# A change to a kernel

A Trainium2 kernel in Tile. Each change is traced through the code before it is run; then its result is given, and at the end why.

## The inputs

From the reference program:

~~~python
D_MODEL = 1024
BATCH = 1
SEQ = 512
DEPTH = 2
POOL_WIDTH = D_MODEL // 4
POOL_WINDOWS = (2, 4, 8, 16)
POOL_GROUPS = len(POOL_WINDOWS)
POOL_GROUP_DIM = POOL_WIDTH // POOL_GROUPS
CONV_WIDTH = D_MODEL // 4
CONV_K = 3
HEAD_DIM = 64
ATTN_HEADS = 8
ATTN_WIDTH = ATTN_HEADS * HEAD_DIM
ROPE_DIM = HEAD_DIM // 4
ROPE_THETA = 500000.0
MOBA_BLOCK = 256
MOBA_TOPK = 3
Q_CHUNK = 32
N_BRANCH = 3
IN_WIDTH = POOL_WIDTH + 3 * CONV_WIDTH + 3 * ATTN_WIDTH + N_BRANCH * D_MODEL
D_FF = -(-8 * D_MODEL // (3 * 256)) * 256
EPS = 1e-6
NEG = -1e30
POS_OFFSET_MAX = 1024
kernel_name = "hybrid_pool_conv_moba_adaln_block"
_drawn_inputs = setup_inputs
def setup_inputs(seed: int = 0) -> dict:
    key = jax.random.key(seed)
    ks = jax.random.split(key, 24)
    L = DEPTH
    def nrm(k, shape, fan_in, gain=1.0):
        return gain * fan_in ** -0.5 * jax.random.normal(k, shape, jnp.float32)
    def gain_init(k, shape):
        return 1.0 + 0.1 * jax.random.normal(k, shape, jnp.float32)
    x = jax.random.normal(ks[0], (BATCH, SEQ, D_MODEL), jnp.float32)
    c = jax.random.normal(ks[1], (BATCH, D_MODEL), jnp.float32)
    positions = (jnp.arange(SEQ, dtype=jnp.int32)[None, :]
                 + jax.random.randint(ks[2], (BATCH, 1), 0, POS_OFFSET_MAX, dtype=jnp.int32))
    return {
        "x": x,
        "c": c,
        "positions": positions,
        "norm1_w": gain_init(ks[3], (L, D_MODEL)),
        "norm2_w": gain_init(ks[4], (L, D_MODEL)),
        "w_ada": nrm(ks[5], (L, D_MODEL, 6 * D_MODEL), D_MODEL, 0.5),
        "b_ada": 0.02 * jax.random.normal(ks[6], (L, 6 * D_MODEL), jnp.float32),
        "w_in": nrm(ks[7], (L, D_MODEL, IN_WIDTH), D_MODEL),
        "pool_w": nrm(ks[8], (L, POOL_GROUPS, POOL_GROUP_DIM, POOL_GROUP_DIM), POOL_GROUP_DIM),
        "pool_scale": gain_init(ks[9], (L, POOL_WIDTH)),
        "conv_w": nrm(ks[10], (L, CONV_K, CONV_WIDTH), CONV_K),
        "q_norm_w": gain_init(ks[11], (L, HEAD_DIM)),
        "k_norm_w": gain_init(ks[12], (L, HEAD_DIM)),
        "p_pool": nrm(ks[13], (L, POOL_WIDTH, D_MODEL), POOL_WIDTH),
        "p_conv": nrm(ks[14], (L, CONV_WIDTH, D_MODEL), CONV_WIDTH),
        "p_attn": nrm(ks[15], (L, ATTN_WIDTH, D_MODEL), ATTN_WIDTH),
        "w_out": nrm(ks[16], (L, D_MODEL, D_MODEL), D_MODEL),
        "w_gate": nrm(ks[17], (L, D_MODEL, D_FF), D_MODEL),
        "w_up": nrm(ks[18], (L, D_MODEL, D_FF), D_MODEL),
        "w_down": nrm(ks[19], (L, D_FF, D_MODEL), D_FF),
    }
def setup_inputs(seed=0):
    import zlib
    import numpy as np
    out = dict(_drawn_inputs(seed))
    spreads = {}
    factors = {'q_norm_w': 8.0, 'k_norm_w': 8.0}
    for name, (base, spread) in spreads.items():
        noise = np.random.default_rng([zlib.crc32(name.encode()), seed]).standard_normal(out[name].shape)
        drawn = base * np.exp(spread * noise) if base else spread * noise
        out[name] = __import__('jax').numpy.asarray(drawn.astype(out[name].dtype))
    for name, factor in factors.items():
        out[name] = (out[name] * factor).astype(out[name].dtype)
    return out
~~~

## The kernel

This version passes the check below. Parts that the changes do not touch are left out, as marked.

~~~python
import math
from collections import deque
from contextlib import ExitStack, nullcontext
import numpy as np
import concourse.bass as bass
import concourse.tile as tile
from concourse import mybir
from concourse._compat import with_exitstack
from concourse.masks import make_identity
F32 = mybir.dt.float32
F32R = mybir.dt.float32r
BF16 = mybir.dt.bfloat16
I32 = mybir.dt.int32
AF = mybir.ActivationFunctionType
ALU = mybir.AluOpType
AX = mybir.AxisListType
PSUM = bass.MemoryType.PSUM
P = 128
D = 1024
S = 512
L = 2
KT = D // P
HEADS = 8
HD = 64
PAIRS = HEADS // 2
TT = S // P
ROPE = HD // 4
HALF = ROPE // 2
THETA = 500000.0
WINDOWS = (2, 4, 8, 16)
NWIN = max(WINDOWS)
BLOCK = 256
DFF = 2816
NF = DFF // P
EPS = 1e-6
NEG = -1e30
SCALE = 1.0 / math.sqrt(HD)
C_BLOCKS = 8
FH = NF // 2
FA = 3
PARTS = ((3, 1, 1), (0, 0, 3), (0, 0, 2), (0, 0, 3))
SUMS_AHEAD = 4
DOTS = (8, 8, 2, 0)
RAW, BIG = 3, 46
C_N1, C_N2, C_ADA, C_PS, C_CW = 0, 8, 16, 64, 66
C_QK = 72
NCOL = 74
SH1, SC1, G1, SH2, SC2, G2 = range(6)
TWO_PI = 2.0 * math.pi
# ... lines 50 to 52 left out
ROUND = 1.5 * 2.0**23
PI_SAFE = 3.1415925
WARM = 9
# ... lines 56 to 59 left out
def hybrid_trunk(ctx, tc, xT, ws, ada, cols, pool_w, qk_w, crow, pos, con, out):
    nc = tc.nc
    V, A, T = nc.vector, nc.scalar, nc.tensor
    const = ctx.enter_context(tc.tile_pool(name="const", bufs=1))
    big = ctx.enter_context(tc.tile_pool(name="big", bufs=BIG))
    wp = ctx.enter_context(tc.tile_pool(name="wp", bufs=4))
    work = ctx.enter_context(tc.tile_pool(name="work", bufs=2))
    small = ctx.enter_context(tc.tile_pool(name="small", bufs=4))
    psum = ctx.enter_context(tc.tile_pool(name="psum", bufs=4, space=PSUM))
    uid = [0]
    def nm(s):
        uid[0] += 1
        return f"{s}{uid[0]}"
    def bigt(dt=F32R):
        return big.tile([P, S], dt, tag="big", name=nm("big"))
    def tmp():
        return work.tile([P, S], F32, tag="tmp", name=nm("tmp"), bufs=5)
    def ps_mm():
        return psum.tile([P, S], F32, tag="mm", name=nm("mm"), bufs=4)
    def ps_pair():
        return psum.tile([P, 2, S], F32, tag="pair", name=nm("pair"), bufs=2)
    def w4(shape, dt=F32):
        return work.tile(shape, dt, tag="w4", name=nm("w4"), bufs=6)
    def sm(shape, dt=F32, tag="sm", bufs=8):
        return small.tile(shape, dt, tag=tag, name=nm(tag), bufs=bufs)
    f32 = lambda ap: ap.bitcast(F32)
    TICK = 4 * S
# ... lines 87 to 90 left out
    def run_bulk(amount):
        credit[0] = min(credit[0] + amount, 4.0)
        while bulk and credit[0] >= 0:
            cost, fn = bulk.popleft()
            credit[0] -= cost
            fn()
    def flush_bulk():
        while bulk:
            bulk.popleft()[1]()
    def tick():
        for f in list(fibers):
            f[0] -= 1
            if f[0] <= 0:
                n = next(f[1], None)
                if n is None:
                    fibers.remove(f)
                else:
                    f[0] = n
        run_bulk(bulk_rate[0])
    def drain():
        while fibers:
            tick()
    def matmul(*a, **k):
        tc.keep_in_program_order(T.matmul(*a, **k))
    def pin(ins):
        return tc.keep_in_program_order(ins)
    def transpose(*a):
        tc.keep_in_program_order(T.transpose(*a))
    def mm3(o, lhs, rhs, start, stop, main=True, **more):
        matmul(o, lhs[0], rhs[0], start=start, stop=False, **more)
        matmul(o, lhs[0], rhs[1], start=False, stop=False, **more)
        matmul(o, lhs[1], rhs[0], start=False, stop=stop, **more)
        if main:
            clock[0] += o.shape[-1]
            if clock[0] >= TICK:
                clock[0] -= TICK
                tick()
    def cut(pair, *ix):
        return pair[0][ix], pair[1][ix]
    def table(func, after):
        A.activation(sm([P, 1], tag="tab", bufs=1), after, func)
    blank = const.tile([P, 1], F32, name="blank")
    V.memset(blank, 0.0)
    table(AF.Silu, blank)
    x = [const.tile([P, S], F32, name=f"x{k}") for k in range(KT)]
    colt = const.tile([P, L, NCOL], F32, name="colt")
    cont = const.tile([P, con.shape[1]], F32, name="cont")
    qkw = const.tile([P, L, 2, ROPE], F32, name="qkw")
    post = const.tile([P, TT], I32, name="post")
    csil = const.tile([P, D], F32, name="csil")
# ... lines 141 to 146 left out
    INVC = [cont[:, 4:4 + NWIN], cont[:, 4 + NWIN:4 + 2 * NWIN]]
    FREQ = cont[:, 4 + 2 * NWIN:4 + 2 * NWIN + HALF]
    ident = const.tile([P, P], F32, name="ident")
    make_identity(nc, ident)
    ones_r = const.tile([P, P], F32R, name="ones")
    ones = f32(ones_r)
    nc.gpsimd.memset(ones, 1.0)
    mask = const.tile([P, P], F32, name="mask")
    nc.gpsimd.memset(mask, 0.0)
    nc.gpsimd.affine_select(out=mask, in_=mask, compare_op=ALU.is_ge, fill=NEG,
                            base=0, pattern=[[-1, P]], channel_multiplier=1)
    epst = const.tile([P, 1], F32, name="epst")
# ... lines 159 to 161 left out
    for blocks in _plan():
        for i, b in enumerate(blocks):
            place[b] = (off, len(blocks), i)
        off += len(blocks) * P * P
    def runs(l, blocks):
        i = 0
        while i < len(blocks):
            off, n, at = place[blocks[i]]
            j = i + 1
            while j < len(blocks) and place[blocks[j]] == (off, n, at + j - i):
                j += 1
            src = ws[l, off:off + n * P * P].rearrange("(p f) -> p f", p=P)
            yield i, j - i, src[:, at * P:(at + j - i) * P]
            i = j
    def fetch(tile, l, blocks):
        for i, n, src in runs(l, blocks):
            nc.sync.dma_start(tile[:, i:i + n].rearrange("p b n -> p (b n)"), src)
    HK = KT // 2
    class Sums:
        def __init__(self, l, m, j):
            self.l, self.m, self.j = l, m, j
        def blocks(self, kk, jj):
            return [(self.m, kk * HK + c, self.j + jj) for c in range(HK)]
        def source(self, kk, jj):
            (_, n, src), = runs(self.l, self.blocks(kk, jj))
            return src
        def begin(self):
            self.s12, self.s43 = w4([P, 2, HK * P]), w4([P, 2, HK * P])
            targets = ((self.s12[:, 0], (1, 1)), (self.s43[:, 1], (0, 0)))
            for dst, _ in targets:
                nc.gpsimd.dma_start(dst, self.source(0, 1))
            for dst, other in targets:
                nc.gpsimd.dma_start(dst, self.source(*other), accum_op=ALU.add)
        def first(self):
            raw = rawt()
            fetch(raw, self.l, self.blocks(0, 0) + self.blocks(1, 0))
            flat = raw.rearrange("p (g b) n -> p g (b n)", g=2)
            pin(V.tensor_add(self.s12[:, 1], self.s12[:, 0], flat[:, 0]))
            pin(V.tensor_add(self.s43[:, 0], self.s12[:, 1], flat[:, 1]))
            return split_w(raw, C_BLOCKS)
        def sums(self, which):
            t = (self.s12, self.s43)[which]
            return split_w(t.rearrange("p g (b n) -> p (g b) n", n=P), C_BLOCKS)
    class GateUp:
        SUBS = 7
        def __init__(self, l, j):
            self.l, self.pair = l, [Sums(l, m, j) for m in ("gate", "up")]
        def begin(self):
            for s in self.pair:
                s.begin()
        def load(self, sub):
            if sub < 2:
                return self.pair[sub].first()
            if sub < 6:
                return self.pair[sub % 2].sums(sub // 2 - 1)
            raw = rawt()
            fetch(raw, self.l, self.pair[0].blocks(1, 1) + self.pair[1].blocks(1, 1))
            return split_w(raw, C_BLOCKS)
    def feed_forward():
        column = lambda m, n: [(m, k, n) for k in range(KT)]
        j0 = 0
        for along, single, pairs in PARTS:
            if along:
                yield from ([(m, k, j0 + j) for m in ("gate", "up") for j in range(along)] for k in range(KT))
            j = j0 + along
            for _ in range(single):
                yield from (column("gate", j), column("up", j))
                j += 1
            for _ in range(pairs):
                yield j
                j += 2
            down = [("down", k, n) for n in range(KT) for k in range(j0, j)]
            yield from (down[i:i + C_BLOCKS] for i in range(0, len(down), C_BLOCKS))
            j0 = j
    items = []
    for l in range(L):
        first_part = [b for b in _plan() if b[0][0] not in ("gate", "up", "down")]
        for blocks in first_part + list(feed_forward()):
            if isinstance(blocks, int):
# ... lines 241 to 244 left out
    at = [0, 0]
    loaded = deque()
    hold, dots_after, last_split, scaled = [None], [None], [None], [None]
    def rawt():
        return wp.tile([P, C_BLOCKS, P], F32, tag="raw", name=nm("raw"), bufs=RAW)
    def split_w(raw, n):
        hi = wp.tile([P, C_BLOCKS, P], F32R, tag="whi", name=nm("whi"), bufs=5)
        A.activation(hi[:, :n], raw[:, :n], AF.Copy)
        lo = wp.tile([P, C_BLOCKS, P], F32R, tag="wlo", name=nm("wlo"), bufs=5)
        with tc.issue_after(hold[0].ins) if hold[0] is not None else nullcontext():
            ins = V.tensor_sub(lo[:, :n], raw[:, :n], f32(hi)[:, :n])
        pin(ins)
        return hi, lo
    split_after, last_hi = [None], [None]
    fetch_after = [None]
    def load_w():
        while at[1] < min(at[0] + 1 + SUMS_AHEAD, len(items)):
            sums, sub = items[at[1]]
            if sums is not None and sub == 0:
                sums.begin()
            at[1] += 1
        sums, what = items[at[0]]
        at[0] += 1
        if sums is not None:
            return sums.load(what)
        l, blocks = what
        raw = rawt()
        with tc.issue_after(fetch_after[0].ins) if fetch_after[0] is not None else nullcontext():
            fetch(raw, l, blocks)
        with tc.issue_after(split_after[0].ins) if split_after[0] is not None else nullcontext():
            return split_w(raw, len(blocks))
    ahead_now = [4]
    def next_w(ahead=None):
        ahead = ahead_now[0] if ahead is None else ahead
        while at[0] < len(items) and len(loaded) <= ahead:
            loaded.append(load_w())
        return loaded.popleft()
    def wblk(w, b):
        return w[0][:, b, :], w[1][:, b, :]
    def wrow(w, b0):
        return (w[0][:, b0:b0 + 4, :].rearrange("p b n -> p (b n)"),
                w[1][:, b0:b0 + 4, :].rearrange("p b n -> p (b n)"))
    mod = [const.tile([P, 6, KT], F32, name=f"mod{l}") for l in range(L)]
    amod = [[const.tile([P, KT], F32, name=f"am{l}{i}") for i in range(2)] for l in range(L)]
    def fold_scale(l, i, j0, j1):
        part = SC1 if i == 0 else SC2
        nw = colt[:, l, (C_N1 if i == 0 else C_N2) + j0:(C_N1 if i == 0 else C_N2) + j1]
        V.scalar_tensor_tensor(amod[l][i][:, j0:j1], mod[l][:, part, j0:j1], 1.0, nw,
                               op0=ALU.add, op1=ALU.mult)
    def ada_dot(aw, l, part, j):
        return V.scalar_tensor_tensor(aw, aw, 1.0, csil, op0=ALU.mult, op1=ALU.mult,
                                      accum_out=mod[l][:, part, j:j + 1])
    def issued_after(ins):
        return tc.issue_after(ins.ins) if ins is not None else nullcontext()
    def ada_first_load(j, after=None, parts=(SC1, SH1)):
        tiles = {}
        for part in parts:
            tiles[part] = w4([P, D])
            with issued_after(after):
                nc.sync.dma_start(tiles[part], ada[0, part, j])
        return tiles
    first_dots = {}
    abias = const.tile([P, KT], F32, name="abias")
    minus = const.tile([P, KT], F32, name="minus")
    def ada_first(j, tiles, part):
        first_dots[j, part] = pin(ada_dot(tiles[part], 0, part, j))
        m = mod[0][:, part, j:j + 1]
        if part == SC1:
            ins = A.activation(amod[0][0][:, j:j + 1], m, AF.Identity, scale=minus[:, j:j + 1],
                               bias=abias[:, j:j + 1])
        else:
            ins = A.activation(m, m, AF.Identity, bias=colt[:, 0, C_ADA + part * KT + j:C_ADA + part * KT + j + 1])
        if j == 0:
            pin(ins)
    def ada_step(l, part, j, early):
        aw = wp.tile([P, D], F32, tag="raw", name=nm("raw"), bufs=RAW) if early else w4([P, D])
        nc.sync.dma_start(aw, ada[l, part, j])
        with tc.issue_after(dots_after[0].ins) if dots_after[0] is not None else nullcontext():
            ins = ada_dot(aw, l, part, j)
        pin(ins)
    def ada_end(l, part):
        m = mod[l][:, part]
        V.tensor_add(m, m, colt[:, l, C_ADA + part * KT:C_ADA + (part + 1) * KT])
        if part in (SC1, SC2):
            fold_scale(l, 0 if part == SC1 else 1, 0, KT)
        if part == G1:
            V.tensor_scalar(m, m, 0.5, None, op0=ALU.mult)
    def ada_tasks(l, parts, early=False):
        out = []
        for part in parts:
            for j in range(KT):
                out.append((1.2, lambda part=part, j=j: ada_step(l, part, j, early)))
            out.append((0.2, lambda part=part: ada_end(l, part)))
        return out
    cosc = const.tile([P, TT, ROPE], F32, name="cosc")
    sins = const.tile([P, TT, ROPE], F32, name="sins")
    def rotary():
        posf = const.tile([P, TT], F32, name="posf")
        pin(V.tensor_copy(posf, post))
        ang = const.tile([P, TT, HALF], F32, name="ang")
        pin(V.tensor_mul(ang, posf.unsqueeze(2).to_broadcast([P, TT, HALF]),
                     FREQ.unsqueeze(1).to_broadcast([P, TT, HALF])))
        for which in range(2):
            y = sm([P, TT, HALF], tag="rope", bufs=4)
            pin(V.tensor_scalar(y, ang, 1.0 / TWO_PI, 0.25 * which, op0=ALU.mult, op1=ALU.add))
            pin(V.tensor_scalar(y, y, ROUND, ROUND, op0=ALU.add, op1=ALU.subtract))
            r = sm([P, TT, HALF], tag="rope", bufs=4)
            pin(V.scalar_tensor_tensor(r, y, -RED1, ang, op0=ALU.mult, op1=ALU.add))
            pin(V.scalar_tensor_tensor(r, y, -RED2, r, op0=ALU.mult, op1=ALU.add))
            pin(V.scalar_tensor_tensor(r, y, -RED3, r, op0=ALU.mult, op1=ALU.add))
            pin(V.tensor_scalar(r, r, 0.5 * math.pi * which, PI_SAFE, op0=ALU.add, op1=ALU.min))
            pin(V.tensor_scalar(r, r, -PI_SAFE, None, op0=ALU.max))
            dst = (sins, cosc)[which]
            pin(A.activation(dst[:, :, :HALF], r, AF.Sin))
            pin(V.tensor_copy(dst[:, :, HALF:], dst[:, :, :HALF]))
    class Norm:
        def __init__(self, one=False):
            self.one = one
            self.low = []
            self.acc = bigt(F32)
            self.last = bigt(F32)
            self.sums = [(bigt(), bigt()) for _ in range(1 if one else 2)]
            self.rstd = bigt(F32)
            self.hi = [bigt() for _ in range(KT)]
            self.lo = [bigt() for _ in range(KT)]
        def add(self, k, lo, hi):
            if k == 0:
                A.activation(self.acc[:, lo:hi], x[k][:, lo:hi], AF.Square)
            elif k < KT - 1:
                sq = tmp()
                A.activation(sq[:, lo:hi], x[k][:, lo:hi], AF.Square)
                V.tensor_add(self.acc[:, lo:hi], self.acc[:, lo:hi], sq[:, lo:hi])
                if k == KT - 2 and not self.one:
                    self.split(0, self.acc[:, lo:hi], lo, hi)
            elif self.one:
                c = slice(lo, hi)
                pin(V.tensor_mul(self.last[:, c], x[k][:, c], x[k][:, c]))
                pin(V.tensor_add(self.acc[:, c], self.acc[:, c], self.last[:, c]))
                self.split(0, self.acc[:, c], lo, hi)
            else:
                c = slice(lo, hi)
                A.activation(self.sums[1][0][:, c], x[k][:, c], AF.Square)
                pin(V.tensor_mul(self.last[:, c], x[k][:, c], x[k][:, c]))
                pin(V.tensor_sub(self.sums[1][1][:, c], self.last[:, c], f32(self.sums[1][0])[:, c]))
        def split(self, i, src, lo, hi):
            c = slice(lo, hi)
            A.activation(self.sums[i][0][:, c], src, AF.Copy)
            V.tensor_sub(self.sums[i][1][:, c], src, f32(self.sums[i][0])[:, c])
        def stat(self, lo, hi, bank):
            parts = [t for s in self.sums for t in s]
            for n, t in enumerate(parts):
                matmul(bank[:, lo:hi], ones_r, t[:, lo:hi], start=(n == 0), stop=(n == len(parts) - 1))
            self.newton(lo, hi, bank)
        def newton(self, lo, hi, bank):
            n = hi - lo
            ss = bank[:, lo:hi]
            y, t = tmp(), tmp()
            A.activation(y[:, :n], ss, AF.Abs_reciprocal_sqrt, bias=epst, scale=1.0 / D)
            V.scalar_tensor_tensor(t[:, :n], ss, D * EPS, y[:, :n], op0=ALU.add, op1=ALU.mult)
            V.scalar_tensor_tensor(t[:, :n], t[:, :n], -0.5 / D, y[:, :n], op0=ALU.mult, op1=ALU.mult)
            V.scalar_tensor_tensor(self.rstd[:, lo:hi], t[:, :n], 1.5, y[:, :n],
                                   op0=ALU.add, op1=ALU.mult)
            self.y = y
        def apply(self, l, i, k, lo, hi):
            a = amod[l][i][:, k:k + 1]
            sh = mod[l][:, SH1 if i == 0 else SH2, k:k + 1]
            t = tmp()
            behind = self.low[-2] if lo > 0 and k == 2 else None
            with tc.issue_after(behind.ins) if behind is not None else nullcontext():
                ins = V.scalar_tensor_tensor(t[:, lo:hi], x[k][:, lo:hi], a, self.rstd[:, lo:hi],
                                             op0=ALU.mult, op1=ALU.mult)
            if k == 0:
                scaled[0] = ins
            A.activation(self.hi[k][:, lo:hi], t[:, lo:hi], AF.Identity, bias=sh)
            ins = V.scalar_tensor_tensor(self.lo[k][:, lo:hi], t[:, lo:hi], sh,
                                         f32(self.hi[k])[:, lo:hi], op0=ALU.add, op1=ALU.subtract)
            self.low.append(ins)
            if i == 1:
                A.activation(self.h[k][:, lo:hi], t[:, lo:hi], AF.Identity, bias=sh)
            return ins
        def first_scaled(self, k):
            self.t = tmp()
            pin(V.scalar_tensor_tensor(self.t, x[k], amod[0][0][:, k:k + 1], self.rstd,
                                       op0=ALU.mult, op1=ALU.mult))
        def first_hi(self, k):
            last_hi[0] = A.activation(self.hi[k], self.t, AF.Identity, bias=mod[0][:, SH1, k:k + 1])
        def first_lo(self, k):
            pin(V.scalar_tensor_tensor(self.lo[k], self.t, mod[0][:, SH1, k:k + 1], f32(self.hi[k]),
                                       op0=ALU.add, op1=ALU.subtract))
        def k(self, k):
            return self.hi[k], self.lo[k]
    def split_from(src, scale=None):
        hi, lo = bigt(), bigt()
        if scale is None:
            A.activation(hi, src, AF.Copy)
            last_split[0] = V.tensor_sub(lo, src, f32(hi))
        else:
            A.activation(hi, src, AF.Copy, scale=scale)
            V.scalar_tensor_tensor(lo, src, scale, f32(hi), op0=ALU.mult, op1=ALU.subtract)
        return hi, lo
    def second(nrm, l, i, bank):
        hold[0] = None
        nrm.stat(BLOCK, S, bank)
        for k, lo, hi in HALVES[3:]:
            nrm.apply(l, i, k, lo, hi)
        loaded.append(load_w())
        for k, lo, hi in REST:
            nrm.apply(l, i, k, lo, hi)
    HALVES = [(k, h * BLOCK, (h + 1) * BLOCK) for h in range(2) for k in range(3)]
    REST = [(k, 0, S) for k in range(3, KT)]
    def rsqrt_small(ss, shape, n):
        v, y, t = sm(shape, tag="rq", bufs=3), sm(shape, tag="rq", bufs=3), sm(shape, tag="rq", bufs=3)
        V.tensor_scalar(v, ss, 1.0 / n, EPS, op0=ALU.mult, op1=ALU.add)
        yi = y.bitcast(I32)
        V.tensor_scalar(yi, v.bitcast(I32), 1, None, op0=ALU.arith_shift_right)
        V.tensor_scalar(yi, yi, -1.0, float(0x5F3759DF), op0=ALU.mult, op1=ALU.add)
        for _ in range(4):
            V.tensor_mul(t, v, y)
            V.scalar_tensor_tensor(t, t, -0.5, y, op0=ALU.mult, op1=ALU.mult)
            V.scalar_tensor_tensor(y, t, 1.5, y, op0=ALU.add, op1=ALU.mult)
        return y
    def qk_evac(which, qk, ss, t, src):
        A.activation(qk[t][:, which], src.rearrange("p (h d) -> p h d", d=HD), AF.Copy)
        sq = tmp()
        A.activation(sq, src, AF.Square)
        V.tensor_reduce(ss[:, t, which, :], sq.rearrange("p (h d) -> p h d", d=HD), axis=AX.X, op=ALU.add)
    def rope_tables(l):
        wc, wsn = sm([P, TT, 2, ROPE], tag="rtab", bufs=2), sm([P, TT, 2, ROPE], tag="rtab", bufs=2)
        for o, src in ((wc, cosc), (wsn, sins)):
            V.tensor_mul(o, src.unsqueeze(2).to_broadcast([P, TT, 2, ROPE]),
                         qkw[:, l].unsqueeze(1).to_broadcast([P, TT, 2, ROPE]))
        return wc, wsn
    def rope(qk, t, wc, wsn):
        shape = [P, 2, HEADS, ROPE]
        r = tmp()
        rot = r[:, :2 * P].rearrange("p (w h d) -> p w h d", h=HEADS, d=ROPE)
        crs = r[:, 2 * P:].rearrange("p (w h d) -> p w h d", h=HEADS, d=ROPE)
        q = qk[t][:, :, :, 0:ROPE]
        V.tensor_mul(rot, q, wc[:, t].unsqueeze(2).to_broadcast(shape))
        V.tensor_mul(crs, q, wsn[:, t].unsqueeze(2).to_broadcast(shape))
        V.tensor_sub(q[:, :, :, 0:HALF], rot[:, :, :, 0:HALF], crs[:, :, :, HALF:ROPE])
        V.tensor_add(q[:, :, :, HALF:ROPE], rot[:, :, :, HALF:ROPE], crs[:, :, :, 0:HALF])
    def to_features(l, qk, which, hp):
        pt = ps_mm()
        for t in range(TT):
            transpose(pt[:, t * P:(t + 1) * P],
                      qk[t][:, which, 2 * hp:2 * hp + 2, :].rearrange("p h d -> p (h d)"), ident)
        return split_from(pt, scale=colt[:, l, C_QK + which:C_QK + which + 1])
    GAP = (2, 3, 3, 3)
    WAIT = (2, 3, 3, 2)
    first_two, last_one = {}, {}
    def unit(hp, i, q, k, v, y, nrq, prq):
        w = P * (i + 1)
        def scores(o, i, n):
            for z, (qa, ka) in enumerate(((0, 0), (0, 1), (1, 0))):
                for a in range(2):
                    r = slice(a * HD, (a + 1) * HD)
                    matmul(o[:, a], q[qa][r, i * P:(i + 1) * P], k[ka][r, :n], start=(z == 0), stop=(z == 2))
        if i == 0:
            s = first_two[hp] = ps_pair()
            for u in range(2):
                scores(s[:, :, u * BLOCK:(u + 1) * BLOCK], u, BLOCK)
            diag = s.rearrange("p a (g c) -> p a g c", c=P)[:, :, 0:TT:TT - 1]
            V.tensor_add(diag, diag, mask.unsqueeze(1).unsqueeze(1).to_broadcast([P, 2, 2, P]))
        elif i == 1:
            s = first_two.pop(hp)[:, :, BLOCK:]
        elif i == 2:
            s, last_one[hp] = ps_pair(), ps_pair()
            for u, o in ((2, s), (3, last_one[hp])):
                scores(o[:, :, :(u + 1) * P], u, (u + 1) * P)
        else:
            s = last_one.pop(hp)
        cell = lambda: sm([P, 2], tag="asm", bufs=16)
        nsc, sc = nrq[:, i, 2 * hp:2 * hp + 2], prq[:, i, 2 * hp:2 * hp + 2]
        m, nb, den = cell(), cell(), cell()
        pr = [tmp() for _ in range(2)]
        if w <= BLOCK:
            V.tensor_reduce(m, s[:, :, :w], axis=AX.X, op=ALU.max)
            V.tensor_mul(nb, m, nsc)
            for a in range(2):
                A.activation(pr[a][:, :w], s[:, a, :w], AF.Exp, bias=nb[:, a:a + 1],
                             scale=sc[:, a:a + 1], accum_out=den[:, a:a + 1])
        else:
            past, own, diag = s[:, :, :BLOCK], s[:, :, BLOCK:w], s[:, :, i * P:w]
            gs, under, mp, nbp, d2 = cell(), cell(), cell(), cell(), cell()
            V.tensor_reduce(gs, past, axis=AX.X, op=ALU.add)
            V.tensor_reduce(mp, past, axis=AX.X, op=ALU.max)
            V.tensor_mul(under, gs, sc)
            V.tensor_scalar(under, under, NEG * BLOCK * SCALE, None, op0=ALU.is_lt)
            V.tensor_add(diag, diag, mask.unsqueeze(1).to_broadcast([P, 2, P]))
            V.scalar_tensor_tensor(mp, under, NEG, mp, op0=ALU.mult, op1=ALU.add)
            V.tensor_reduce(m, own, axis=AX.X, op=ALU.max)
            V.tensor_max(m, m, mp)
            V.tensor_mul(nb, m, nsc)
            V.scalar_tensor_tensor(nbp, under, NEG, nb, op0=ALU.mult, op1=ALU.add)
            if i == TT - 1:
                yield 1
            for a in range(2):
                A.activation(pr[a][:, BLOCK:w], own[:, a], AF.Exp, bias=nb[:, a:a + 1],
                             scale=sc[:, a:a + 1], accum_out=den[:, a:a + 1])
            for a in range(2):
                A.activation(pr[a][:, :BLOCK], past[:, a], AF.Exp, bias=nbp[:, a:a + 1],
                             scale=sc[:, a:a + 1], accum_out=d2[:, a:a + 1])
            V.tensor_add(den, den, d2)
        V.reciprocal(den, den)
        for a in range(2):
            V.tensor_scalar(pr[a][:, :w], pr[a][:, :w], den[:, a:a + 1], None, op0=ALU.mult)
        yield WAIT[i]
        pt = [None] * 2
        for aa in ([0, 1],) if i < 2 else ([0], [1]):
            n = len(aa)
            tp = ps_mm().rearrange("p (j a q) -> p j a q", a=n, q=P)[:, :i + 1]
            for a in aa:
                for j in range(i + 1):
                    transpose(tp[:, j, a - aa[0], :], pr[a][:, j * P:(j + 1) * P], ident)
            both = w4([P, i + 1, n, 2, P], F32R)
            A.activation(both[:, :, :, 0], tp, AF.Copy)
            V.tensor_sub(both[:, :, :, 1], tp, f32(both)[:, :, :, 0])
            for a in aa:
                pt[a] = both[:, :, a - aa[0]]
        yield 2
        po = (s[:, 0] if i >= 2 else ps_mm()).rearrange("p (a h q) -> p a h q", a=2, h=2)
        for a in range(2):
            for j in range(i + 1):
                matmul(po[:, a].rearrange("p h q -> p (h q)"), v[hp // 2][j][:, hp % 2 * 2 + a].rearrange("p h d -> p (h d)"),
                       pt[a][:, j].rearrange("p h q -> p (h q)"), start=(j == 0), stop=(j == i))
        c = slice(i * P, (i + 1) * P)
        t = tmp()
        part, total = t[:HD, :2 * P].rearrange("p (a q) -> p a q", a=2), t[:, 2 * P:3 * P]
        A.activation(part, po[HD:, :, 0], AF.Copy)
        V.tensor_add(part, part, po[:HD, :, 1])
        for a in range(2):
            V.tensor_add(total[a * HD:(a + 1) * HD], part[:, a], po[:HD, a, 0])
        if i == 1:
            yield 1
        A.activation(y[0][:, c], total, AF.Copy)
        V.tensor_sub(y[1][:, c], total, f32(y[0])[:, c])
    def start(gen):
        n = next(gen, None)
        if n is not None:
            fibers.append([n, gen])
    def attention(l, qk, v, nrq, prq, y_attn):
        for hp in range(PAIRS):
            q = to_features(l, qk, 0, hp)
            yield 1
            k = to_features(l, qk, 1, hp)
            y = bigt(), bigt()
            y_attn.append(y)
            yield 2
            for i in range(TT):
                start(unit(hp, i, q, k, v, y, nrq, prq))
                if i < TT - 1:
                    yield GAP[i]
            yield 1
    scratch = ps_pair()
    norm = Norm()
    rows = [ps_mm(), ps_mm()]
    for i in range(WARM):
        if i == 5:
            transpose(scratch[:, 0, :KT], c8, ident[:KT, :KT])
            A.activation(ccol, scratch[:, 0, :KT], AF.Silu)
            table(AF.Abs_reciprocal_sqrt, ccol[:, 0:1])
        if i == 6:
            for j in range(KT):
                transpose(rows[j // 4][:, j % 4 * P:(j % 4 + 1) * P], ccol[:, j:j + 1].to_broadcast([P, P]), ident)
        matmul(scratch[:, 1, :P], ones, ones, start=True, stop=True)
    first = [ada_first_load(0, None, (SC1,))]
    step = []
    pin(V.tensor_scalar(minus, colt[:, 0, C_N1:C_N1 + KT], -1.0, None, op0=ALU.mult))
    pin(V.scalar_tensor_tensor(abias, colt[:, 0, C_ADA + SC1 * KT:C_ADA + (SC1 + 1) * KT], 1.0,
                               minus, op0=ALU.add, op1=ALU.mult))
    sq = [bigt(F32) for _ in range(KT)]
    for k in range(KT):
        if k == 0 or (k % 2 == 1 and k < KT - 1):
            step.append(pin(V.tensor_mul(sq[k], x[k], x[k])))
        else:
            if k in (2, 4):
                h = k // 2 - 1
                pin(A.activation(csil[:, h * S:(h + 1) * S], rows[h], AF.Copy))
            pin(A.activation(sq[k], x[k], AF.Square))
        if k % 2 == 1:
            step.append(pin(V.tensor_add(sq[k], sq[k - 1], sq[k])))
            matmul(scratch[:, 0], ones, sq[k], start=(k == 1), stop=(k == KT - 1))
    first[0].update(ada_first_load(0, step[3], (SH1,)))
    idle = ps_mm()
    for _ in range(WARM2):
        matmul(idle[:, :P], ones, ones, start=True, stop=True)
    y, y2, t = bigt(F32), bigt(F32), bigt(F32)
    A.activation(y, scratch[:, 0], AF.Abs_reciprocal_sqrt, bias=epst, scale=1.0 / D)
    split_after[0] = A.activation(y2, y, AF.Square, scale=(0.5 / D) ** 0.5)
    ada_first(0, first[0], SC1)
    ada_first(0, first[0], SH1)
    pin(V.scalar_tensor_tensor(t, scratch[:, 0], D * EPS, y2, op0=ALU.add, op1=ALU.mult))
    pin(V.scalar_tensor_tensor(norm.rstd, t, 1.5, y, op0=ALU.subtract, op1=ALU.mult))
    norm.first_scaled(0)
    norm.first_hi(0)
    fetch_after[0] = step[4]
    loaded.append(load_w())
    split_after[0] = last_hi[0]
# ... lines 644 to 658 left out
    for l in range(L):
        col = lambda c, n=1: colt[:, l, c:c + n]
        pair_a, pair_b = ps_pair(), scratch
        q_ps = [ps_mm(), pair_a[:, 0], pair_a[:, 1], pair_b[:, 0]]
        f_ps = [ps_mm(), ps_mm(), ps_mm()]
        held = {}
        for n, (k, lo, hi) in enumerate([(k, 0, S) for k in range(KT)] if l == 0 else HALVES + REST):
            if l == 0:
                if k + 3 < KT:
# ... lines 668 to 676 left out
                if k + 2 < KT:
                    norm.first_lo(k + 2)
            if k not in held:
                held[k] = next_w(0 if l == 0 else (2, 1)[n] if n < 2 else None)
            if l > 0 and n == 3:
                bulk.extend(later)
                bulk_rate[0] = 0.75
            w = held[k]
            h = norm.k(k)
            for t in range(lo // P, hi // P):
                if (l > 0, n, t) == (True, 1, 1):
                    second(norm, l, 0, bank)
                mm3(q_ps[t], cut(h, slice(None), slice(t * P, (t + 1) * P)), wrow(w, 0), k == 0, k == KT - 1)
            for z in range(3):
                mm3(f_ps[z][:, lo:hi], wblk(w, 4 + z), cut(h, slice(None), slice(lo, hi)),
                    k == 0 and lo == 0, k == KT - 1)
        del held
        qk = [w4([P, 2, HEADS, HD]) for _ in range(TT)]
        ss = sm([P, TT, 2, HEADS], tag="ssq", bufs=1)
        for t in range(TT):
            qk_evac(0, qk, ss, t, q_ps[t])
        def feature_tile(o, w):
            for k in range(KT):
                mm3(o, wblk(w, k), norm.k(k), k == 0, k == KT - 1)
        def wide():
            pr = ps_pair()
            groups = [ps_mm(), ps_mm(), pr[:, 0], pr[:, 1]]
            for c in range(4):
                w = next_w()
                order = [(kk, t) for kk in range(2) for t in range(TT)]
                for kk, t in sorted(order, key=lambda o: o[1]) if c == 3 else order:
                    k = 2 * c + kk
                    mm3(groups[t], cut(norm.k(k), slice(None), slice(t * P, (t + 1) * P)),
                        wrow(w, 4 * kk), k == 0, k == KT - 1)
            return groups
        pw = {}
        def pool_weights():
            pwr = tmp()[:, :2 * P].rearrange("p (g n) -> p g n", n=P)
            nc.gpsimd.memset(pwr, 0.0)
            for g in range(4):
                r = slice((g % 2) * HD, (g % 2 + 1) * HD)
                nc.sync.dma_start(pwr[r, g // 2, r], pool_w[l, g])
            pw["h"] = work.tile([P, 2, P], F32R, tag="pwh", name=nm("pwh"), bufs=1)
            pw["l"] = work.tile([P, 2, P], F32R, tag="pwl", name=nm("pwl"), bufs=1)
            pin(A.activation(pw["h"], pwr, AF.Copy))
            pin(V.tensor_sub(pw["l"], pwr, f32(pw["h"])))
        pooled = {}
        def pool_chain(j, src):
# ... lines 725 to 727 left out
            def step(shift):
                a_, b_ = cur[0], bigt(F32)
                V.tensor_copy(b_[:, :shift], a_[:, :shift])
                if (j, shift) in ((0, 2), (1, 8)):
                    V.scalar_tensor_tensor(b_[:, shift:], a_[:, :S - shift], M4 if j == 0 else M16,
                                           a_[:, shift:], op0=ALU.mult, op1=ALU.add)
                else:
                    V.tensor_add(b_[:, shift:], a_[:, :S - shift], a_[:, shift:])
                cur[0] = b_
            def finish():
                s_, po = cur[0], tmp()
                V.scalar_tensor_tensor(po[:, NWIN:], s_[:, NWIN:], INV[:, j:j + 1], u[:, NWIN:],
                                       op0=ALU.mult, op1=ALU.subtract)
                V.tensor_mul(po[:, :NWIN], s_[:, :NWIN], INVC[j])
                V.tensor_sub(po[:, :NWIN], po[:, :NWIN], u[:, :NWIN])
                pooled[j] = split_from(po)
            for shift in ((1, 2) if j == 0 else (1, 2, 4, 8)):
                bulk.append((0.6, lambda shift=shift: step(shift)))
            bulk.append((1.5, finish))
        cv = {}
        def conv_chain(j, z):
            def go():
                c = bigt(F32)
                cv[j] = c
                A.activation(c, z, AF.Copy, scale=col(C_CW + 2 * 2 + j))
                for shift, w in ((1, C_CW + 2), (2, C_CW)):
                    V.scalar_tensor_tensor(c[:, shift:], z[:, :S - shift], col(w + j), c[:, shift:],
                                           op0=ALU.mult, op1=ALU.add)
            bulk.append((1.3, go))
# ... lines 757 to 765 left out
        for j in range(2):
            if j == 1:
                pu = ps_mm()
                feature_tile(pu, next_w())
                uc[1] = bigt(F32)
                A.activation(uc[1], pu, AF.Copy)
            pc = ps_mm()
            feature_tile(pc, next_w())
            flush_bulk()
# ... lines 775 to 781 left out
        k_ps = wide()
        for t in range(TT):
            qk_evac(1, qk, ss, t, k_ps[t])
        flush_bulk()
        y_pool, y_conv = [], []
        wc, wsn = rope_tables(l)
        rs = []
        nrq, prq = sm([P, TT, HEADS], tag="nrq", bufs=2), sm([P, TT, HEADS], tag="nrq", bufs=2)
        def rstds():
            y = rsqrt_small(ss, [P, TT, 2, HEADS], HD)
            rs.append(y)
            V.tensor_scalar(nrq, y[:, :, 0], -SCALE, None, op0=ALU.mult)
            V.tensor_scalar(prq, y[:, :, 0], SCALE, None, op0=ALU.mult)
        def scale_k(t):
            V.tensor_mul(qk[t][:, 1], qk[t][:, 1], rs[0][:, t, 1].unsqueeze(2).to_broadcast([P, HEADS, HD]))
        bulk.append((1.6, rstds))
        for t in range(TT):
            bulk.append((1.5, lambda t=t: (scale_k(t), rope(qk, t, wc, wsn))))
        bulk.extend(gains[4:])
        v_ps = wide()
        v = [[bigt().rearrange("p (n h d) -> p n h d", n=4, h=2) for _ in range(TT)] for _ in range(2)]
        for t in range(TT):
            for half in range(2):
                src = v_ps[t][:, half * BLOCK:(half + 1) * BLOCK].rearrange("p (n d) -> p n d", d=HD)
                o = v[half][t]
                A.activation(o[:, :, 0], src, AF.Copy)
                V.tensor_sub(o[:, :, 1], src, f32(o)[:, :, 0])
        flush_bulk()
        m01, y_attn = [], []
        fibers.append([3, attention(l, qk, v, nrq, prq, y_attn)])
        for j in range(2):
            pb = ps_mm()
            feature_tile(pb, next_w())
            V.tensor_mul(cv[j], pb, cv[j])
            y_conv.append(split_from(cv[j]))
            pp = ps_mm()
            mm3(pp, (pw["h"][:, j, :], pw["l"][:, j, :]), pooled[j], True, True)
            y_pool.append(split_from(pp, scale=col(C_PS + j)))
# ... lines 820 to 823 left out
        def gate():
            g = ps_mm()
            feature_tile(g, next_w())
            sg = bigt(F32)
            A.activation(sg, g, AF.Tanh, scale=0.5)
            return sg
        def gated(sg, branch):
            V.scalar_tensor_tensor(sg, sg, 1.0, branch, op0=ALU.add, op1=ALU.mult)
        pcw = None
        for j in range(KT):
# ... lines 834 to 836 left out
            b0 = 4 * (j % 2)
            p1, p2 = ps_mm(), ps_mm()
            for z in range(2):
                mm3(p1, wblk(pcw, b0 + z), y_pool[z], z == 0, z == 1)
# ... lines 841 to 849 left out
        for step, j in GATE2:
# ... lines 851 to 855 left out
            if j % 2 == 0:
                aw_ = next_w()
            p1 = ps_mm()
            for z in range(PAIRS):
                mm3(p1, wblk(aw_, 4 * (j % 2) + z), y_attn[z], z == 0, z == PAIRS - 1)
            t = sg2.pop(j)
            gated(t, p1)
            V.tensor_add(t, t, m01[j])
            merged.append(split_from(t))
        flush_bulk()
        def residual(k, src, lo, hi, part):
            V.scalar_tensor_tensor(x[k][:, lo:hi], src, mod[l][:, part, k:k + 1], x[k][:, lo:hi],
                                   op0=ALU.mult, op1=ALU.add)
        def tail(src_of, wblk_of, part, nk, nrm, last, lead=None, halved=2):
            for n in range(KT - halved):
                if n == KT - halved - 1:
                    flush_bulk()
                o = ps_mm()
                for k in range(nk):
                    mm3(o, wblk_of(n, k), src_of(k), k == 0, k == nk - 1)
                residual(n, o, 0, S, part)
                if nrm is not None:
                    nrm.add(n, 0, S)
                if last:
                    nc.sync.dma_start(out[n * P:(n + 1) * P, :], x[n])
            for h in range(2):
                c = slice(h * BLOCK, (h + 1) * BLOCK)
                for n in range(KT - halved, KT):
                    o = ps_mm()
                    for k in range(nk):
                        if nrm is not None and (h, n, k) == ((1, KT - 2, nk // 2) if halved == 2
                                                             else (1, KT - halved + 1, 2)):
                            lead[0]()
                        mm3(o[:, :BLOCK], wblk_of(n, k), cut(src_of(k), slice(None), c), k == 0, k == nk - 1)
                    wait = hold[0] is not None and halved == 2 and (h, n) == (1, KT - halved)
                    with tc.issue_after(scaled[0].ins) if wait else nullcontext():
                        residual(n, o[:, :BLOCK], h * BLOCK, (h + 1) * BLOCK, part)
                    if nrm is not None:
                        nrm.add(n, h * BLOCK, (h + 1) * BLOCK)
                        if (h, n) == (1, KT - 2 if halved == 2 else KT - halved + 1):
# ... lines 896 to 898 left out
        class Blocks:
            def __init__(self, per, few=2):
                self.per, self.few, self.w = per, few, {}
            def __call__(self, n, k):
                b = n * self.per + k
                c = b // C_BLOCKS
                if c not in self.w:
                    self.w[c] = next_w(2 if n >= KT - self.few else None)
                return wblk(self.w[c], b % C_BLOCKS)
        def lead(nrm, ll, i, bank):
            def go():
                nrm.stat(0, BLOCK, bank)
                rest(slice(0, 1))
            def rest(which=slice(1, 3)):
                for k, lo, hi in HALVES[which]:
                    hold[0] = nrm.apply(ll, i, k, lo, hi)
            return go, rest
# ... lines 916 to 920 left out
        table(AF.Abs_reciprocal_sqrt, t[:, 0:1])
        bank = ps_pair()[:, 0]
        tail(lambda k: merged[k], Blocks(KT), G1, KT, n2, False, lead(n2, l, 1, bank))
        norm = n2
        pair_a = ps_pair()
        f_ps = [ps_mm(), ps_mm(), pair_a[:, 0], pair_a[:, 1], ps_mm(), ps_mm()]
        def glu(g, u):
            t = tmp()
            A.activation(t, g, AF.Silu)
            V.tensor_mul(t, u, t)
            act.append(split_from(t))
        forms = []
        def make_forms(c):
# ... lines 934 to 941 left out
            (a, al), (b, bl) = split_from(one), split_from(two)
            first, later = slice(0, BLOCK), slice(BLOCK, S)
            k1, k2 = norm.k(c), norm.k(HK + c)
            forms.append({"B11": cut(k1, slice(None), first), "B21": cut(k2, slice(None), first),
                          "B22": cut(k2, slice(None), later),
                          "T3": (a[:, first], al[:, first]), "R1": (a[:, later], al[:, later]),
                          "-V": (b[:, first], bl[:, first]), "T4": (b[:, later], bl[:, later])})
        def group(o, w, g, name, start):
            for c in range(HK):
                mm3(o, wblk(w, 4 * g + c), forms[c][name], start and c == 0, c == HK - 1,
                    skip_group_check=not start)
        def glu_pair(last):
            both = range(2)
            e = [ps_pair()[:, 0, :BLOCK] for _ in both]
            a, c = [None] * 2, [None] * 2
            one, two = [None] * 2, [None] * 2
            w = [next_w() for _ in both]
            for z in both:
                group(e[z], w[z], 1, "B21", True)
            for z in both:
                a[z], one[z] = ps_mm()[:, :BLOCK], tmp()
                group(a[z], w[z], 0, "B11", True)
                C11 = one[z][:, :BLOCK]
                A.activation(C11, a[z], AF.Copy)
                V.tensor_add(C11, C11, e[z])
            w = [next_w() for _ in both]
            for z in both:
                c[z], two[z] = ps_mm()[:, :BLOCK], tmp()
                group(c[z], w[z], 0, "R1", True)
                A.activation(two[z][:, BLOCK:], c[z], AF.Copy)
            for z in both:
                group(a[z], w[z], 1, "-V", False)
                A.activation(one[z][:, BLOCK:], a[z], AF.Copy)
            w = [next_w(2 if last else None) for _ in both]
            for z in both:
                group(c[z], w[z], 0, "B22", False)
                C12 = one[z][:, BLOCK:]
                V.tensor_add(C12, C12, c[z])
            for z in both:
                group(a[z], w[z], 1, "T3", False)
                m22 = two[z][:, BLOCK:]
# ... lines 983 to 985 left out
            w = next_w(2 if last else None)
            for z in both:
                group(a[z], w, z, "T4", False)
            (g1, u1), (g2, u2) = one, two
# ... lines 990 to 1057 left out
def _blocks(w):
    k, n = w.shape
    return w.reshape(k // P, P, n // P, P).transpose(0, 2, 1, 3)
# ... lines 1061 to 1086 left out
def _stream(**w):
    w = {m: _blocks(v) for m, v in w.items()}
    return np.concatenate([np.stack([w[m][k, n] for m, k, n in chunk], axis=1).reshape(-1)
                           for chunk in _plan()])
def _columns(v):
    return np.asarray(v).reshape(-1, P).T
def _constants():
    con = np.zeros((P, 4 + 2 * NWIN + HALF), np.float32)
    for j in range(2):
        for p in range(P):
            w = WINDOWS[2 * j + p // HD]
            con[p, j] = 1.0 / w
            con[p, 4 + j * NWIN:4 + (j + 1) * NWIN] = 1.0 / np.minimum(np.arange(NWIN) + 1, w)
    con[:, 2] = np.arange(P) >= HD
    con[:, 3] = np.arange(P) >= HD
    con[:, 4 + 2 * NWIN:] = np.float32(THETA) ** (-np.arange(0, ROPE, 2, dtype=np.float32) / ROPE)
    return con
def _qk_columns(w):
    v = np.concatenate([np.ones(ROPE, np.float32), w[ROPE:]])
    return np.concatenate([v, v])[:, None]
# ... lines 1107 to 1123 left out
def kernel(**inputs):
    import concourse.bacc as bacc
    from concourse.bass_utils import run_bass_kernel_spmd
    arrays = _layout({k: np.asarray(v) for k, v in inputs.items()})
    nc = bacc.Bacc("TRN2", target_bir_lowering=False, num_devices=1)
    args = {k: nc.dram_tensor(f"in_{k}", v.shape, mybir.dt.from_np(v.dtype), kind="ExternalInput").ap()
            for k, v in arrays.items()}
    out = nc.dram_tensor("out_0", (D, S), F32, kind="ExternalOutput").ap()
    with tile.TileContext(nc) as tc:
        hybrid_trunk(tc, out=out, **args)
    r = run_bass_kernel_spmd(nc, [{f"in_{k}": v for k, v in arrays.items()}], core_ids=[0])
    return np.ascontiguousarray(r.results[0]["out_0"].T).reshape(1, S, D)
~~~

## The check

Each version is built for the chip and then run in the instruction-level simulator with its race detector on. The run must end, and the outputs must be finite and agree with the reference within bounds. A version can fail by a data race, a semaphore race, a deadlock, NaN or inf, wrong values, a read of memory that it has not written, or a refusal by the build. The simulator fills memory that was never written with NaN and refuses most reads of bytes that still belong to an earlier tile. Tile gives a tile its slot at its first write; tiles of one tag take their slots in the order in which the code first writes them, while other ready work may be reordered; a deadlock over slots is found when the kernel is built.

## Change 1, to the kernel above

~~~diff
--- before.py
+++ after.py
@@ -490,48 +490,55 @@
             transpose(pt[:, t * P:(t + 1) * P],
                       qk[t][:, which, 2 * hp:2 * hp + 2, :].rearrange("p h d -> p (h d)"), ident)
         return split_from(pt, scale=colt[:, l, C_QK + which:C_QK + which + 1])
-    GAP = (2, 3, 3, 3)
+    ORDER = (1, 0, 2, 3)
+    GAP = (2, 2, 2, 3)
     WAIT = (2, 3, 3, 2)
-    first_two, last_one = {}, {}
-    def unit(hp, i, q, k, v, y, nrq, prq):
-        w = P * (i + 1)
-        def scores(o, i, n):
+    banks = {}
+    def all_scores(hp, q, k):
+        far, near, short = ps_pair(), ps_pair(), [ps_mm() for _ in range(2)]
+        for i, of in ((1, short), (0, [near[:, a, 3 * P:] for a in range(2)]),
+                      (2, [near[:, a] for a in range(2)]), (3, [far[:, a] for a in range(2)])):
+            w = P * (i + 1)
             for z, (qa, ka) in enumerate(((0, 0), (0, 1), (1, 0))):
                 for a in range(2):
                     r = slice(a * HD, (a + 1) * HD)
-                    matmul(o[:, a], q[qa][r, i * P:(i + 1) * P], k[ka][r, :n], start=(z == 0), stop=(z == 2))
+                    matmul(of[a][:, :w], q[qa][r, i * P:w], k[ka][r, :w], start=(z == 0), stop=(z == 2))
+        banks[hp] = {0: near[:, :, 3 * P:], 1: short, 2: near, 3: far}
+    def unit(hp, i, q, k, v, y, nrq, prq):
+        w = P * (i + 1)
+        if i == ORDER[0]:
+            all_scores(hp, q, k)
+        s = banks[hp][i]
+        heads = [s[a] if i == 1 else s[:, a] for a in range(2)]
         if i == 0:
-            s = first_two[hp] = ps_pair()
-            for u in range(2):
-                scores(s[:, :, u * BLOCK:(u + 1) * BLOCK], u, BLOCK)
-            diag = s.rearrange("p a (g c) -> p a g c", c=P)[:, :, 0:TT:TT - 1]
-            V.tensor_add(diag, diag, mask.unsqueeze(1).unsqueeze(1).to_broadcast([P, 2, 2, P]))
+            both = banks[hp][2].rearrange("p a (g c) -> p a g c", c=P)[:, :, 2:]
+            V.tensor_add(both, both, mask.unsqueeze(1).unsqueeze(1).to_broadcast([P, 2, 2, P]))
         elif i == 1:
-            s = first_two.pop(hp)[:, :, BLOCK:]
-        elif i == 2:
-            s, last_one[hp] = ps_pair(), ps_pair()
-            for u, o in ((2, s), (3, last_one[hp])):
-                scores(o[:, :, :(u + 1) * P], u, (u + 1) * P)
-        else:
-            s = last_one.pop(hp)
+            for h in heads:
+                V.tensor_add(h[:, P:w], h[:, P:w], mask)
+        elif i == 3:
+            V.tensor_add(s[:, :, i * P:], s[:, :, i * P:], mask.unsqueeze(1).to_broadcast([P, 2, P]))
         cell = lambda: sm([P, 2], tag="asm", bufs=16)
         nsc, sc = nrq[:, i, 2 * hp:2 * hp + 2], prq[:, i, 2 * hp:2 * hp + 2]
         m, nb, den = cell(), cell(), cell()
         pr = [tmp() for _ in range(2)]
         if w <= BLOCK:
-            V.tensor_reduce(m, s[:, :, :w], axis=AX.X, op=ALU.max)
+            if i == 0:
+                V.tensor_reduce(m, s[:, :, :w], axis=AX.X, op=ALU.max)
+            else:
+                for a in range(2):
+                    V.tensor_reduce(m[:, a:a + 1], heads[a][:, :w], axis=AX.X, op=ALU.max)
             V.tensor_mul(nb, m, nsc)
             for a in range(2):
-                A.activation(pr[a][:, :w], s[:, a, :w], AF.Exp, bias=nb[:, a:a + 1],
+                A.activation(pr[a][:, :w], heads[a][:, :w], AF.Exp, bias=nb[:, a:a + 1],
                              scale=sc[:, a:a + 1], accum_out=den[:, a:a + 1])
         else:
-            past, own, diag = s[:, :, :BLOCK], s[:, :, BLOCK:w], s[:, :, i * P:w]
+            past, own = s[:, :, :BLOCK], s[:, :, BLOCK:w]
             gs, under, mp, nbp, d2 = cell(), cell(), cell(), cell(), cell()
             V.tensor_reduce(gs, past, axis=AX.X, op=ALU.add)
             V.tensor_reduce(mp, past, axis=AX.X, op=ALU.max)
             V.tensor_mul(under, gs, sc)
             V.tensor_scalar(under, under, NEG * BLOCK * SCALE, None, op0=ALU.is_lt)
-            V.tensor_add(diag, diag, mask.unsqueeze(1).to_broadcast([P, 2, P]))
             V.scalar_tensor_tensor(mp, under, NEG, mp, op0=ALU.mult, op1=ALU.add)
             V.tensor_reduce(m, own, axis=AX.X, op=ALU.max)
             V.tensor_max(m, m, mp)
@@ -563,7 +570,7 @@
             for a in aa:
                 pt[a] = both[:, :, a - aa[0]]
         yield 2
-        po = (s[:, 0] if i >= 2 else ps_mm()).rearrange("p (a h q) -> p a h q", a=2, h=2)
+        po = (s[:, 0] if i == 2 else ps_mm()).rearrange("p (a h q) -> p a h q", a=2, h=2)
         for a in range(2):
             for j in range(i + 1):
                 matmul(po[:, a].rearrange("p h q -> p (h q)"), v[hp // 2][j][:, hp % 2 * 2 + a].rearrange("p h d -> p (h d)"),
@@ -591,11 +598,9 @@
             y = bigt(), bigt()
             y_attn.append(y)
             yield 2
-            for i in range(TT):
+            for n, i in enumerate(ORDER):
                 start(unit(hp, i, q, k, v, y, nrq, prq))
-                if i < TT - 1:
-                    yield GAP[i]
-            yield 1
+                yield GAP[n]
     scratch = ps_pair()
     norm = Norm()
     rows = [ps_mm(), ps_mm()]
~~~

### Trace

1. The diff, hunk by hunk.
- Hunk 1: adds `ORDER = (1, 0, 2, 3)` and sets `GAP = (2, 2, 2, 3)`. New `all_scores` takes two `pair` tiles (`far`, `near`; bufs=2, two banks each) and two `mm` tiles (`short`; bufs=4) and writes all four score tiles. The diagonal masks move to the top of `unit`. Unit 1 reduces per head.
- Hunk 1, end: drops the later `diag` add for i >= 2.
- Hunk 2: `po` reuses `s[:, 0]` only for i == 2; unit 3 now takes `ps_mm()`.
- Hunk 3: units start in `ORDER`, each followed by `yield GAP[n]`.

2. Shapes. Unit 1 writes `short[a][:, :256]`. Unit 0 writes `near[:, a, 384:512]`, w = 128. Unit 2 writes `near[:, a, :384]`, unit 3 `far[:, a, :512]`. The stationary operand `q[qa][r, i*P:w]` is 64 × 128 for each i, and `k[ka][r, :w]` has w columns. Every output lies within one 2 KiB bank.

3. Do two groups in one bank destroy each other? Units 0 and 2 share the banks of `near`. The Trainium skill ("PSUM — Partial Sum Buffer") states that a first matmul clears the written-bits of its whole bank but not the data. Unit 0's group runs z = 0, 1, 2 to its stop before unit 2's `start=(z == 0)`, so columns 384:512 keep finished sums. The same page warns about different row tiles writing one bank. Head a uses rows `a * HD` and its own bank: `near[:, a]`, `far[:, a]` or `short[a]`. No bank receives both heads.

4. Masks. `banks[hp][2].rearrange(..., c=P)[:, :, 2:]` selects column groups 2 and 3. Group 2 (256:384) is unit 2's diagonal and group 3 (384:512) is unit 0's. Unit 0 starts before unit 2, so `V.tensor_reduce(m, own, ...)` follows the add. Unit 1 masks `h[:, 128:256]` and unit 3 masks `s[:, :, 384:]`. Each diagonal is masked once, and each add has one PSUM input plus the SBUF `mask`, which is legal on VectorE.

5. Timeline in ticks. `tick` walks a copy of `fibers` with `attention` first, and a unit is not decremented in the tick that starts it. With unit 1 of a pair at T, unit 0 starts at T+2, unit 2 at T+4, unit 3 at T+6. After `yield 3` comes q at T+9, k at T+10, and the next unit 1 at T+12.
- Unit 1: transposes T+3, `po` T+5, tail T+6.
- Unit 0: Exp T+2, transposes T+4, `po` T+6.
- Unit 2: Exp T+4, transposes T+7, `po` T+9.
- Unit 3: reductions T+6, Exp T+7, transposes T+9, `po` T+11.
The last trip, hp = 3, has the same offsets.

6. Is `po = s[:, 0]` for unit 2 safe? At T+9 it fills all 512 columns of `near` bank 0, including unit 0's 384:512. Unit 0's last read of those columns is its Exp at T+2, and unit 2's is at T+4. Both are earlier accesses of the same tile, so the overwrite is ordered behind them.

7. `pair` slots. `far` is last read at T+7, `near` at T+9 (`po[:HD, a, 0]`). The next pair writes them at T+12. First writes go `near`, then `far`; slots are given at first write, so the order of the `ps_pair()` calls has no effect. Before hp = 0, `pr` of `wide()` is evacuated into `v` before the fiber is appended. Is `scratch`, used as `pair_b`, still live? Its last printed reader in layer 0 is `qk_evac(0, ...)`. Two tiles fit two slots. In layer 1 the line `pair_a, pair_b = ps_pair(), scratch` depends on lines left out; the passing code already held two `pair` tiles at i == 2, so the peak of two is unchanged.

8. `mm` slots, four. A tick fires inside a main `mm3`, so main groups may be open. `feature_tile` holds one, with readers issued right after it. `p1, p2` hold up to two. At T the fiber adds `short[0]` and `short[1]`, read by the mask add, reduce and Exp in that same tick, none of which needs TensorE. The peak is 2 + 2 = 4. At T+9 the sequence is `pt`, two `tp` tiles, each read out in its own tick before the next is written, so it recycles through the free slots. The new unit 3 `po` at T+11 is likewise consumed in its tick. The lines around `p1, p2` and `GATE2` are partly left out; the printed ones show at most two main tiles open.

9. `tmp` slots, five. `pr` is first written at the Exp and last read by the transposes: unit 1 T to T+3, unit 0 T+2 to T+4, unit 2 T+4 to T+7, unit 3 T+7 to T+9. `t = tmp()` lives T+5 to T+6 (unit 1), T+6 (unit 0), T+9, T+11.
- T+2: 2 + 2 = 4.
- T+4: `attention` runs first, so unit 2's pair is written before unit 0 transposes: 2 + 2 = 4.
- T+6: unit 2's pair, unit 1's `t` finishing, unit 0's `t`: at most 4.
- T+7: unit 2 transposes before unit 3's Exp, since it is earlier in `fibers`; at most 4.
One slot remains for the main stream or bulk work, whose printed `tmp` tiles, apart from the one of `first_scaled`, are read in the call that writes them. The count never passes 5.

10. `w4` slots, six. `both` lives two ticks: unit 1 one tile T+3 to T+5, unit 0 one T+4 to T+6, unit 2 two T+7 to T+9, unit 3 two T+9 to T+11. The four `qk` tiles live until hp = 3's k at its T-2. At T+9, list order is `attention` (q), unit 2 (`po` matmuls read its two tiles), unit 3. Unit 3's writes wait on readers already issued, so 4 + 2 = 6 fits. The old schedule started units at T, T+2, T+5, T+8 with one overlap pattern no wider than two tiles either; the new peak is also two.

11. `asm` cells, sixteen. Units 0 and 1 take 3 each, finished in their tick. Unit 2 takes 8 at T+4, finished there. Unit 3 takes 8 over T+6 to T+7. The ring is never short.

12. Outputs. Each unit writes `y[0][:, c]` and `y[1][:, c]` for its own i, so all four column blocks are filled regardless of order. The pair period is 12 ticks as before (2+3+3+1+1+2), and the last unit ends at T+11 against T+13 earlier. The readers of `y_attn` therefore meet completed tiles no later than before.

13. Weighing. Values, masks and accumulation groups trace correctly. The riskiest new access is `po = s[:, 0]` over unit 0's columns, closed by unit 0's Exp at T+2 on the same tile. The tightest resource is `mm` at 4 of 4, closed by the in-tick reads of `short`. A slot deadlock through unprinted main-stream lines remains the possible fault. The forecast is a pass.

Verdict before the run: it passes the check (chance of passing: 77 in 100).

### Result

The version passed the check. It also gave the right result on a Trainium2 chip.

## Why change 1 passed

A near version failed with a data race:

~~~text
PsumBankConflict: PSUM bank conflict (core 0): PE WRITE(mm251_1281) and the earlier PE WRITE(mm251_1281) both use PSUM bank 7, partitions 0-31, and nothing orders them: the earlier instruction is PE instruction #558 and engine PE is only synchronized with PE instructions through #529. PSUM collision: two Tensor Engine matmuls from different row tiles (stationary operands at SBUF partitions 0 and 64, tiling mode 64x128) write the same PSUM bank quadrant (partitions 0-127 and 0-127) without ordering. The PE array runs different row tiles of one tiling mode concurrently; on trn2 this is NRT error 1004 (PSUM_COLLISION) at 4 or more fp32 columns per matmul and silently wrong sums at 1-2 columns.
[cut]
~~~

From that version to this one (the hunks that bear on the fault; one other is left out):

~~~diff
--- before.py
+++ after.py
@@ -496,31 +496,27 @@
     banks = {}
     def all_scores(hp, q, k):
-        far, near, short = ps_pair(), ps_pair(), ps_mm().rearrange("p (a n) -> p a n", a=2)
-        place_of = {0: near[:, :, 3 * P:], 1: short, 2: near[:, :, :3 * P], 3: far}
-        streams = []
-        for a, order in enumerate(((1, 0, 2, 3), (2, 1, 0, 3))):
-            r = slice(a * HD, (a + 1) * HD)
-            streams.append(deque((place_of[i][:, a], q[qa][r, i * P:(i + 1) * P], k[ka][r, :(i + 1) * P], z)
-                                 for i in order for z, (qa, ka) in enumerate(((0, 0), (0, 1), (1, 0)))))
-        done = [0, 0]
-        while any(streams):
-            a = 0 if not streams[1] or (streams[0] and done[0] <= done[1]) else 1
-            o, lhs, rhs, z = streams[a].popleft()
-            matmul(o, lhs, rhs, start=(z == 0), stop=(z == 2))
-            done[a] += o.shape[-1]
-        for i in range(TT):
-            banks[hp, i] = near if i == 2 else place_of[i]
-        banks[hp] = near
+        far, near, short = ps_pair(), ps_pair(), [ps_mm() for _ in range(2)]
+        for i, of in ((1, short), (0, [near[:, a, 3 * P:] for a in range(2)]),
+                      (2, [near[:, a] for a in range(2)]), (3, [far[:, a] for a in range(2)])):
+            w = P * (i + 1)
+            for z, (qa, ka) in enumerate(((0, 0), (0, 1), (1, 0))):
+                for a in range(2):
+                    r = slice(a * HD, (a + 1) * HD)
+                    matmul(of[a][:, :w], q[qa][r, i * P:w], k[ka][r, :w], start=(z == 0), stop=(z == 2))
+        banks[hp] = {0: near[:, :, 3 * P:], 1: short, 2: near, 3: far}
     def unit(hp, i, q, k, v, y, nrq, prq):
         w = P * (i + 1)
         if i == ORDER[0]:
             all_scores(hp, q, k)
-        s = banks.pop((hp, i))
+        s = banks[hp][i]
+        heads = [s[a] if i == 1 else s[:, a] for a in range(2)]
         if i == 0:
-            near = banks.pop(hp).rearrange("p a (g c) -> p a g c", c=P)[:, :, 2:]
-            V.tensor_add(near, near, mask.unsqueeze(1).unsqueeze(1).to_broadcast([P, 2, 2, P]))
-        elif i != 2:
-            diag = s[:, :, i * P:]
-            V.tensor_add(diag, diag, mask.unsqueeze(1).to_broadcast([P, 2, P]))
+            both = banks[hp][2].rearrange("p a (g c) -> p a g c", c=P)[:, :, 2:]
+            V.tensor_add(both, both, mask.unsqueeze(1).unsqueeze(1).to_broadcast([P, 2, 2, P]))
+        elif i == 1:
+            for h in heads:
+                V.tensor_add(h[:, P:w], h[:, P:w], mask)
+        elif i == 3:
+            V.tensor_add(s[:, :, i * P:], s[:, :, i * P:], mask.unsqueeze(1).to_broadcast([P, 2, P]))
         cell = lambda: sm([P, 2], tag="asm", bufs=16)
         nsc, sc = nrq[:, i, 2 * hp:2 * hp + 2], prq[:, i, 2 * hp:2 * hp + 2]
~~~

The most exposed place is the bank placement of the score matmuls in `all_scores`. Head a reads `r = slice(a * HD, (a + 1) * HD)`, so its stationary operand starts at partition 0 or 64, and the two heads are different row tiles.

The Trainium skill ("PSUM — Partial Sum Buffer") states that different row tiles must not write one bank at the same time and that software has to keep them apart. The message states the same rule.

What holds is `[ps_mm() for _ in range(2)]`, assigned to `short`. It gives unit 1 a whole [128, 512] fp32 bank per head, as `near[:, a]` and `far[:, a]` do for the other units.

The near version wrote `ps_mm().rearrange("p (a n) -> p a n", a=2)`: 256 columns per head, both in one 2 KiB bank. Its streams were staggered, `(1, 0, 2, 3)` and `(2, 1, 0, 3)`, but a stagger is issue order, not a wait. The message names one `mm` tile, `mm251_1281`, written twice in bank 7 from partitions 0 and 64, which is that `short`: it is the only `mm` tile that the score matmuls write.

In the kernel before the change, `o[:, a]` of a `ps_pair()` kept the heads in separate banks. The chip run of this version was also right.

The trace in hindsight. Step 3 decided it: one bank per head, `short[a]` included.

Step 10: its peak of two tiles for the old schedule is right, but "one overlap pattern" is false. In the old schedule, unit 0 holds its `both` tile from T+2 to T+4 and unit 1 from T+5 to T+7. Unit 2 holds two from T+8 to T+10 and unit 3 two from T+11 to T+13, with no overlap. In the new schedule, units 2 and 3 meet at T+9.

Steps 7, 8 and 9 rested partly on left-out main-stream lines. The pass settles the slot-deadlock doubt of step 13.

To carry over. When score matmuls whose stationary operands start at partitions 0 and 64 are repacked in PSUM, check that each row tile writes its own bank. Disjoint columns of one bank or staggered issue order do not keep them apart.
